# A change to a kernel

A Trainium2 kernel in raw Bass. Each change is traced through the code before it is run; then its result is given, and at the end why.

## The inputs

From the reference program:

~~~python
D_MODEL = 2048
BATCH = 1
SEQ = 256
DEPTH = 2
N_META = 16
HEAD_DIM = 64
SSM_WIDTH = D_MODEL // 2
SSM_GROUP = 16
SSM_GROUPS = SSM_WIDTH // SSM_GROUP
SSM_STATE = 64
FOX_WIDTH = D_MODEL // 4
FOX_HEADS = FOX_WIDTH // HEAD_DIM
DSA_WIDTH = D_MODEL - SSM_WIDTH - FOX_WIDTH
DSA_HEADS = DSA_WIDTH // HEAD_DIM
KV_RANK = D_MODEL // 16
IDX_HEADS = 16
IDX_DIM = 64
TOPK_MAX = 256
ROPE_THETA = 500000.0
ROT_DIM = HEAD_DIM // 4
D_FF = 11 * D_MODEL // 4
CONV_WIDTH = 3
Q_BLOCK = 128
LN_EPS = 1e-5
RMS_EPS = 1e-6
NEG_INF = -1e30
DT_MIN = 0.001
DT_MAX = 0.1
ALPHA = (2.0 * DEPTH) ** 0.25
BETA = (8.0 * DEPTH) ** -0.25
IN_SPLITS = (SSM_WIDTH, FOX_WIDTH, FOX_WIDTH, FOX_WIDTH, FOX_HEADS, DSA_WIDTH, KV_RANK,
             IDX_HEADS * IDX_DIM, IDX_DIM, IDX_HEADS)
IN_WIDTH = sum(IN_SPLITS)
SPLIT_POINTS = tuple(int(s) for s in np.cumsum(IN_SPLITS)[:-1])
GROUP_SPLIT_POINTS = (SSM_WIDTH, SSM_WIDTH + FOX_WIDTH)
kernel_name = 'hybrid_s5_fox_dsa_trunk'
~~~

The reference program's inputs, by name, type and shape:

~~~text
x: float32 [1, 256, 2048]
meta_tokens: float32 [16, 2048]
ln_in_g: float32 [2048]
ln_in_b: float32 [2048]
w_in: float32 [2, 2048, 4312]
ssm_lam_re: float32 [2, 64, 64]
ssm_lam_im: float32 [2, 64, 64]
ssm_log_dt: float32 [2, 64]
ssm_b_re: float32 [2, 64, 64, 16]
ssm_b_im: float32 [2, 64, 64, 16]
ssm_c_re: float32 [2, 64, 16, 64]
ssm_c_im: float32 [2, 64, 16, 64]
ssm_d: float32 [2, 1024]
ssm_glu_w: float32 [2, 1024, 1024]
ssm_glu_b: float32 [2, 1024]
fox_f_bias: float32 [2, 8]
kv_norm_g: float32 [2, 128]
w_kv_up: float32 [2, 128, 1024]
mix_norm_g: float32 [2, 2048]
w_out: float32 [2, 2048, 2048]
ln1_g: float32 [2, 2048]
ln1_b: float32 [2, 2048]
w_up: float32 [2, 2048, 11264]
conv_w: float32 [2, 3, 11264]
conv_b: float32 [2, 11264]
w_down: float32 [2, 5632, 2048]
ln2_g: float32 [2, 2048]
ln2_b: float32 [2, 2048]
~~~

## The kernel

This version passes the check below. Parts that the changes do not touch are left out, as marked.

~~~python
from contextlib import ExitStack
import concourse.bass as bass
import numpy as np
from concourse import mybir
F32 = mybir.dt.float32
F32R = mybir.dt.float32r
ALU = mybir.AluOpType
ACT = mybir.ActivationFunctionType
AX_X = mybir.AxisListType.X
P = 128
D_MODEL, SEQ, N_META, DEPTH = 2048, 256, 16, 2
NT = SEQ + N_META
HEAD = 64
SSM_W, GROUP, STATE = D_MODEL // 2, 16, 64
HEADS = 8
# ... lines 16 to 20 left out
LN_EPS, RMS_EPS = 1e-5, 1e-6
# ... lines 22 to 24 left out
SCALE = HEAD ** -0.5
TWO_PI_LOW = 6.283185
ROUND = 12582912.0
DT = D_MODEL // P
FT = D_FF // P
UT = SSM_W // P
ST = SSM_W // GROUP * STATE // P
MASK_T = 96
QT = [(s, min(MASK_T, NT - s)) for s in range(0, NT, MASK_T)]
# ... lines 34 to 42 stand in the diff
def first_block(layer, phase):
    names = list(PHASES)
    return layer * BLOCKS_PER_LAYER + sum(PHASES[n][0] * PHASES[n][1] for n in names[:names.index(phase)])
def first_group(layer, phase):
    names = list(PHASES)
    return layer * GROUPS_PER_LAYER + sum(PHASES[n][0] for n in names[:names.index(phase)])
# ... lines 49 to 67 stand in the diff
PIVOT = 3 * DT // 4
LAST_T0 = (N_META - 2, N_META)
UNITS = 2 * HEADS * NQ
S_BANKS = (4, 5, 3)
# ... lines 72 to 78 stand in the diff
for _name, _cols in (("ident", P), ("ones", P), ("perm", P), ("rope_c", NT), ("rope_s", NT), ("time", NT),
                     ("causal", MASK_T), ("sel", 2 * HEADS), ("later", NT // 2)):
# ... lines 81 to 85 left out
for _name, _cols in (("ln_in_g", DT), ("ln_in_b", DT), ("ln1_g", DEPTH * DT), ("ln1_b", DEPTH * DT),
# ... lines 87 to 89 left out
                     ("lam_re", DEPTH * ST), ("lam_im", DEPTH * ST), ("log_dt", DEPTH * ST)):
# ... lines 91 to 98 stand in the diff
            return ctx.enter_context(nc.semaphore(name))
# ... lines 100 to 113 left out
        ones, _ = place("ones_p", [P, P])
        rstd, _ = place("rstd", [P, NT])
# ... lines 116 to 124 left out
        w_lo, e = place("w_lo", [P, SLOTS, KB, 2 * P], F32R, at=e)
# ... lines 126 to 132 left out
        proj, e = place("proj", [P, 36, NT], at=high)
        kv, e = place("kv", [P, 8, NT], at=e)
        y_lo = [place("gated_lo", [P, UT, NT], F32R, at=e)[0], place("attended_lo", [P, UT, NT], F32R, at=high)[0]]
        in_lo = [place("in_lo_a", [P, SLOTS // 2, KB, 2 * P], F32R, at=e)[0]]
        yssm, e = place("yssm", [P, UT, NT], at=e)
        gated_w = [place(f"gated_w{b}", [P, KB, 2 * P], F32R, at=a)[0] for b, a in enumerate(
            (high + 4 * NT * IQ0, high + 4 * NT * IQ0 + 4 * KB * 2 * P, high + 4 * NT * FV0, e))]
# ... lines 140 to 144 left out
        sel_r, e = place("sel_r", [P, 2 * HEADS], F32R, at=e)
# ... lines 146 to 149 left out
        gate_sq, _ = place("gate_sq", [P, UT, NT], at=e - UT * NT * 4)
        work, e2 = place("work", [P, 2, NQ, NT], at=e)
        probs, e2 = place("probs", [P, 3, NT], at=e2)
        pt, e2 = place("pt", [P, 2, NQ, MASK_T], at=e2)
# ... lines 154 to 157 left out
        stat, e = place("stat", [P, 5, 8], at=e)
# ... lines 159 to 161 left out
        y_hi, e = place("y_hi", [P, DT, NT], F32R, at=y_at)
# ... lines 163 to 182 left out
        cum, e = place("cum", [P, NT], F32R, at=max(e, y_at + UT * NT * 4))
        assert y_at + UT * NT * 4 <= e - NT * 4 and e <= end, (e, end)
        ps = ctx.enter_context(nc.psum_tensor("ps", [P, 8, 512], F32))
        def const(name, rows=P, cols=None):
            at, n = CONST[name]
            return cst[0:rows, at:at + (cols or n)]
# ... lines 189 to 195 stand in the diff
            return slice(4 * c, 4 * c + 4) if c < PIVOT // 4 else slice(PIVOT + 2 * c - 6, PIVOT + 2 * c - 4)
        def norm_base(n):
            return 5 * n - 1 if n else 0
# ... lines 199 to 207 stand in the diff
        w_loaded = [sem(f"w_loaded{s}") for s in range(SLOTS)]
        block_used = sem("block_used")
        hi_made, in_lo_made, lo_made = sem("hi_made"), sem("in_lo_made"), sem("lo_made")
        psum_free = sem("psum_free")
# ... lines 212 to 222 left out
        p_made, p_read, s_made, y_mm, y_read = (sem(n) for n in ("p_made", "p_read", "s_made", "y_mm", "y_read"))
        gelu_made, sig_made, glu_made, glu_sq, glu_ms, glu_sd, ymul = (sem(n) for n in (
            "gelu_made", "sig_made", "glu_made", "glu_sq", "glu_ms", "glu_sd", "ymul"))
        glu_summed = sem("glu_summed")
        rot_made, roped = sem("rot_made"), sem("roped")
# ... lines 228 to 233 left out
        score_made, max_made, prob_made, ptr_made, pt_made, o_made, den_made, o_read = (sem(n) for n in (
            "score_made", "max_made", "prob_made", "ptr_made", "pt_made", "o_made", "den_made", "o_read"))
        ysq, ysd, ynorm, yt_mm, yt_made = (sem(n) for n in ("ysq", "ysd", "ynorm", "yt_mm", "yt_made"))
        yhi_made, ylo_made = sem("yhi_made"), sem("ylo_made")
# ... lines 238 to 243 left out
        def _(sp):
            for c in range(4):
                sp.dma_start(h[:, 4 * c:4 * c + 4, :], x[:, 4 * c:4 * c + 4, :]).then_inc(x_loaded[c], 16)
            sp.dma_start(par[:, :], params).then_inc(par_loaded, 16)
# ... lines 248 to 258 stand in the diff
                            sp.wait_ge(free, it * SLOTS + (count + b + 1))
                            sp.dma_start(raw[:, b, :, :], src).then_inc(w_loaded[b], 16)
# ... lines 261 to 278 left out
        def _(pe):
            def products(l, phase, rhs, ready, t0=0):
# ... lines 281 to 283 left out
                with pe.Fori(0, groups // body) as it:
                    for g in range(body):
                        pe.wait_ge(psum_free, it * body + g0 + g + 1)
                        for b in range(blocks):
                            n = g * blocks + b
                            slot = (b0 + n) % SLOTS
                            pe.wait_ge(lo_made, it * (body * blocks) + (s0 + n + 1))
                            split_block(phase, slot, b, 2 * (g % 2), blocks * KB, rhs, ready if g == 0 else None, t0)
                        if phase != "up" and g == 2:
                            pe.wait_ge(h_summed, it * body + (PIVOT // 2 * (2 * l + (phase == "down")) + 2))
# ... lines 294 to 313 stand in the diff
                for k in range(DT):
                    if k % 4 == 0:
                        pe.wait_ge(x_loaded[k // 4], 16)
                    mm = pe.matmul(ps[:, 4, 0:NT], ones[:, :], h[:, k, :], start=k == 0, stop=k == DT - 1)
                mm.then_inc(mean_made, 1)
# ... lines 319 to 343 left out
            def chunk_kernel(l, m):
                pe.wait_ge(cap_made, l * UT + m + 1)
                pe.wait_ge(p_read, l * UT + m + 1)
                for c in range(2):
                    for e in range(4):
                        mm = pe.matmul(ps[32 * e:32 * e + 32, 6, 0:P], abp[:, CH - 1, c, e, :],
                                       cap[:, m % 2, c, e, 0:CH, :].rearrange("p k q -> p (k q)"), start=c == 0, stop=c == 1)
                mm.then_inc(k_mm, 1)
            def chunk_sums(l, m):
                pe.wait_ge(abt_made, l * UT + m + 1)
                if m:
                    pe.wait_ge(y_read, l * UT + m)
                step = 2 * m + 1
                made = [r for s in range(step) for r in ROPE_STEPS.get(s, ())] + list(ROPE_STEPS.get(step, ()))[0:1]
                if made:
                    pe.wait_ge(roped, l * ROPES + max(made) + 1)
                if step > MS_STEP:
                    pe.wait_ge(ckv_sd, l + 1)
                done = [t for s in range(step) for t in KV_STEPS.get(s, ())] + list(KV_STEPS.get(step, ()))[0:1]
                if done:
                    pe.wait_ge(kv_made, l * 8 + max(done) + 1)
                for c in range(2):
                    for s in range(CH):
                        for e in range(4):
                            rows = slice(32 * e, 32 * e + 32)
                            mm = pe.matmul(ps[:, 4 + e, c * NJ:c * NJ + NJ], abt[rows, s, c, :],
                                           proj[rows, U0 + m, s * NJ:s * NJ + NJ], start=s == 0, stop=s == CH - 1)
                mm.then_inc(p_made, 1)
            def chunk_outputs(l, m):
# ... lines 373 to 377 left out
                for r in range(CH):
                    for c in range(2):
                        for e in range(4):
# ... lines 381 to 392 stand in the diff
                if half < len(ropes):
# ... lines 394 to 428 stand in the diff
                ke = qs + qn
                b = slice(64 * (hd % 2), 64 * (hd % 2) + 64)
                s = ps[0:qn, S_BANKS[n % 3], 0:ke]
                if n >= 3:
# ... lines 433 to 439 stand in the diff
                                   start=False, stop=True)
                else:
                    pe.matmul(s, proj[b, DQ0 + hd // 2, qs:ke], kv[b, hd // 2, 0:ke], start=True, stop=False)
                    mm = pe.matmul(s, ident_r[0:qn, 0:qn], dsa_bias[0:qn, q, 0:ke], start=False, stop=True)
                mm.then_inc(score_made, 1)
# ... lines 445 to 455 left out
            def weighted_values(l, n):
# ... lines 457 to 465 left out
                mm.then_inc(o_made, 1)
            def transpose_values(l):
# ... lines 468 to 474 stand in the diff
                    mm.then_inc(vt_made, 1)
# ... lines 476 to 494 left out
            def output_transposes(l, kind, q):
# ... lines 496 to 503 left out
                mm.then_inc(yt_mm, 1)
            pe.wait_ge(ones_made, 1)
# ... lines 506 to 544 stand in the diff
                mm.then_inc(iwt_made, 1)
                transpose_values(l)
                pe.wait_ge(iw_made, l + 1)
                for g in range(4):
# ... lines 549 to 552 left out
                    if g == 0:
                        pe.wait_ge(v_made, 6 * (l + 1))
                        pe.wait_ge(gelu_made, l + 1)
# ... lines 556 to 558 left out
                pe.wait_ge(psum_free, first_group(l, "glu") + 4 + 2)
# ... lines 560 to 567 stand in the diff
                        weighted_values(l, n - 3)
                    if n == GATE_NORM:
                        pe.wait_ge(glu_summed, l + 1)
                        for j in range(2):
                            mm = pe.matmul(ps[:, 0, 0:NT], ones[:, :], gate_sq[:, 6 + j, :], start=j == 0, stop=j == 1)
# ... lines 573 to 580 stand in the diff
                products(l, "out", lambda k: (y_hi[:, UT + k, :], y_lo[1][:, k, :]), lambda k: (ylo_made, 4 * l + k // 4 + 3))
                pe.wait_ge(psum_free, first_group(l, "out") + 8 + 2)
# ... lines 583 to 589 left out
        def _(act):
            def cast(l, phase, n, loop=0):
                b = first_block(l, phase) + n
                slot = b % SLOTS
                act.wait_ge(w_loaded[slot], loop * (16 // SLOTS) + (b // SLOTS + 1) * 16)
                if b >= SLOTS:
                    act.wait_ge(block_used, loop + (b - SLOTS + 1))
                act.activation(w_hi[:, slot, :, :], raw[:, slot, :, :], ACT.Copy).then_inc(hi_made, 1)
# ... lines 598 to 625 left out
            for l in range(DEPTH):
# ... lines 627 to 635 left out
                def read_group(g):
                    act.wait_ge(block_used, first_block(l, "in") + 4 * (g + 1))
                    bank = 2 * (g % 2)
                    dst, src = proj[:, 2 * g:2 * g + 2, :], ps[:, bank:bank + 2, 0:NT]
                    if g < UT // 2:
                        dst = dst.rearrange("p m (r j) -> p m r j", r=CH)
                        src = src.rearrange("p m (j r) -> p m r j", r=CH)
# ... lines 643 to 649 stand in the diff
# ... lines 650 to 668 left out
                def read_outputs(m):
                    act.wait_ge(y_mm, l * UT + m + 1)
# ... lines 671 to 678 stand in the diff
                    if step == STEPS - 1:
                        act.wait_ge(y_read, UT * (l + 1))
                        act.activation(proj[:, 0:UT, :], proj[:, 0:UT, :], ACT.Gelu_apprx_tanh).then_inc(gelu_made, 1)
                    if step == MS_STEP + 1:
                        act.wait_ge(ckv_ms, l + 1)
                        act.activation(rstd[:, :], ps[:, 7, 0:NT], ACT.Sqrt, bias=RMS_EPS, scale=1.0 / KV_RANK).then_inc(ckv_sd, 1)
                    if step == GATE_STEP:
# ... lines 686 to 688 left out
                        act.activation(fgate[:, 1, :], fgate[:, 1, :], ACT.Ln, bias=1.0).then_inc(f_ln, 1)
                    kvs = KV_STEPS.get(step, ())
                    for i in range(4):
                        if i % 2 == 0 and kvs:
                            t = kvs[i // 2]
                            act.wait_ge(kv_mm, l * 8 + t + 1)
# ... lines 695 to 707 stand in the diff
                            read_transposes(m)
                for n in range(6):
                    kn = QT[n % NQ][1]
                    act.wait_ge(vt_made, 6 * l + n + 1)
                    act.activation(v_tok[0:kn, n // NQ, n % NQ, :], ps[0:kn, V_BANKS[n], :], ACT.Copy).then_inc(v_made, 1)
                def gate_out(g):
                    if g < 4:
                        act.wait_ge(block_used, first_block(l, "glu") + 2 * (g + 1))
# ... lines 716 to 740 left out
                def output_deviations(kind):
                    act.wait_ge(ysq, 6 * l + NQ * (kind + 1))
                    for q in range(NQ):
                        n = NQ * kind + q
                        qn = QT[q][1]
                        act.activation(stat[0:qn, 4, n:n + 1], stat[0:qn, 3, n:n + 1], ACT.Sqrt, bias=RMS_EPS,
                                       scale=1.0 / 512).then_inc(ysd, 1)
                def high_part(c):
                    if c < 2:
                        act.wait_ge(ymul, 2 * l + c + 1)
                    else:
# ... lines 752 to 757 stand in the diff
                        act.wait_ge(max_made, l * UNITS + n + 1)
# ... lines 759 to 766 stand in the diff
                        qn = QT[q][1]
                        act.wait_ge(den_made, l * UNITS + m + 1)
                        act.wait_ge(o_made, l * UNITS + m + 1)
                        act.activation(y_tok[0:qn, kind, q, hd * HEAD:(hd + 1) * HEAD], ps[0:qn, 7, 0:HEAD], ACT.Copy,
                                       scale=stat[0:qn, 2, m % 4:m % 4 + 1]).then_inc(o_read, 1)
                    if n == GATE_NORM + 2:
                        act.wait_ge(glu_ms, l + 1)
# ... lines 774 to 781 stand in the diff
# ... lines 782 to 836 left out
        def _(dve):
            steps = {"n": 0}
            def mark(ins):
                steps["n"] += 1
                ins.then_inc(dve_step, 1)
                return steps["n"]
            def after(n=None):
                dve.wait_ge(dve_step, steps["n"] if n is None else n)
            def spread(ap, n):
                return ap.unsqueeze(1).to_broadcast([ap.shape[0], n, ap.shape[1]])
            def low_part(l, phase, n, loop=0):
                b = first_block(l, phase) + n
                slot = b % SLOTS
                dve.wait_ge(hi_made, loop + (first_split(l, phase) + n + 1))
                dve.tensor_tensor(w_low(phase, slot), raw[:, slot, :, :], w_hi[:, slot, :, :].bitcast(F32),
                                  ALU.subtract).then_inc(in_lo_made if phase == "in" else lo_made, 1)
# ... lines 853 to 923 left out
            def residual(l, phase, g):
                blocks = PHASES[phase][1]
                bank = 0 if phase == "gated" else 2 * (g % 2)
                dve.wait_ge(block_used, first_block(l, phase) + blocks * (g + 1))
                h2, acc = h[:, 2 * g:2 * g + 2, :], ps[:, bank:bank + 2, 0:NT]
                if phase == "out":
                    dve.tensor_tensor(h2, h2, acc, ALU.add).then_inc(psum_free, 1)
                    dve.wait_ge(psum_free, first_group(l, phase) + g + 3)
                else:
                    dve.scalar_tensor_tensor(out=h2, in0=x_lo[:, 2 * g:2 * g + 2, :].bitcast(F32), scalar=ALPHA,
                                             in1=acc, op0=ALU.mult, op1=ALU.add).then_inc(psum_free, 1)
                    dve.wait_ge(psum_free, first_group(l, phase) + g + 3)
                    mark(dve.scalar_tensor_tensor(out=h2, in0=x_hi[:, 2 * g:2 * g + 2, :].bitcast(F32), scalar=ALPHA, in1=h2,
                                                  op0=ALU.mult, op1=ALU.add))
                if g < PIVOT // 2 and phase != "gated":
                    after()
                    n = PIVOT // 2 * (2 * l + (phase == "down")) + g
                    if g == 2:
                        dve.wait_ge(pivot_made, 2 * (2 * l + (phase == "down")) + 1)
                    if g == 0:
                        dve.tensor_copy(hsum[:, :, :], h2).then_inc(h_summed, 1)
                    else:
                        dve.wait_ge(h_summed, n)
                        dve.tensor_tensor(hsum[:, :, :], hsum[:, :, :], h2, ALU.add).then_inc(h_summed, 1)
# ... lines 948 to 1036 left out
            for l in range(DEPTH):
# ... lines 1038 to 1107 left out
                def rope(r):
                    dve.wait_ge(rot_made, l * ROPES + r + 1)
                    mark(dve.tensor_tensor(side[:, 0, :], ps[:, rope_bank(r), 0:NT], const("rope_s"), ALU.mult))
                    mark(dve.tensor_tensor(rope_tile(r), rope_tile(r), const("rope_c"), ALU.mult))
                    after()
                    dve.tensor_tensor(rope_tile(r), rope_tile(r), side[:, 0, :], ALU.add).then_inc(roped, 1)
                def side_work(step, half):
# ... lines 1115 to 1132 left out
                        mark(dve.tensor_copy(sel_r[:, :], const("sel")))
# ... lines 1134 to 1136 left out
                    if step == GATE_STEP and half == 1:
# ... lines 1138 to 1141 left out
                        after()
# ... lines 1143 to 1187 stand in the diff
                                             ALU.mult)
# ... lines 1189 to 1250 left out
                def low_y(c):
                    dve.wait_ge(yhi_made, 4 * l + c + 1)
# ... lines 1253 to 1276 stand in the diff
                        mark(dve.tensor_tensor(gate_sq[:, 4:8, :], gate_sq[:, 4:8, :], gate_sq[:, 0:4, :], ALU.add))
                        after()
                        dve.tensor_tensor(gate_sq[:, 6:8, :], gate_sq[:, 6:8, :], gate_sq[:, 4:6, :], ALU.add).then_inc(glu_summed, 1)
# ... lines 1280 to 1287 left out
                    if GATE_NORM + 4 <= n < GATE_NORM + 8:
# ... lines 1289 to 1291 left out
                        if k % 4 == 3:
# ... lines 1293 to 1303 stand in the diff
                        output_read(0, n - FOX_NORM - 9)
# ... lines 1305 to 1377 left out
def blocks_of(w):
    k, m = w.shape
    return w.reshape(k // (KB * P), KB, P, m // (2 * P), 2 * P).transpose(3, 0, 2, 1, 4).reshape(-1, P, KB * 2 * P)
def constants():
# ... lines 1382 to 1388 left out
    perm = np.zeros((P, P))
# ... lines 1390 to 1402 left out
    put("causal", np.where(np.arange(MASK_T)[None, :] <= np.arange(MASK_T)[:, None], 0.0, NEG))
# ... lines 1404 to 1410 stand in the diff
    z = np.zeros
    x = feature_major(np.concatenate([i["meta_tokens"], i["x"][0]], 0))
    stream = []
    for l in range(DEPTH):
        w = i["w_in"][l]
# ... lines 1416 to 1423 stand in the diff
        stream.append(blocks_of(i["w_down"][l]))
# ... lines 1425 to 1458 left out
~~~

## The check

Each version is built for the chip and then run in the instruction-level simulator with its race detector on. The run must end, and the outputs must be finite and agree with the reference within bounds. A version can fail by a data race, a semaphore race, a deadlock, NaN or inf, wrong values, a read of memory that it has not written, or a refusal by the build. The simulator fills memory that was never written with NaN and refuses most reads of bytes that still belong to an earlier tile.

## Change 1, to the kernel above

~~~diff
--- before.py
+++ after.py
@@ -34,9 +34,9 @@
 NQ = len(QT)
 KB = 4
 SLOTS = 4
-PHASES = {"in": (17, DT // KB, 1), "glu": (4, UT // KB, 4), "gated": (8, UT // KB, 4),
+PHASES = {"in": (15, DT // KB, 1), "glu": (4, UT // KB, 4), "late": (2, DT // KB, 2), "gated": (8, UT // KB, 4),
           "out": (8, UT // KB, 4), "up": (FT, DT // KB, 2), "down": (8, FT // KB, 4)}
-SPLIT = ("in", "gated", "out", "up", "down")
+SPLIT = ("in", "late", "gated", "out", "up", "down")
 BLOCKS_PER_LAYER = sum(g * b for g, b, _ in PHASES.values())
 GROUPS_PER_LAYER = sum(g for g, _, _ in PHASES.values())
 SPLIT_PER_LAYER = sum(PHASES[p][0] * PHASES[p][1] for p in SPLIT)
@@ -49,19 +49,26 @@
 def first_split(layer, phase):
     return layer * SPLIT_PER_LAYER + sum(PHASES[n][0] * PHASES[n][1] for n in SPLIT[:SPLIT.index(phase)])
 def first_low(layer, phase):
-    mine = ("in",) if phase == "in" else ("gated", "out", "up", "down")
+    mine = ("in",) if phase == "in" else ("late", "gated", "out", "up", "down")
     size = {p: PHASES[p][0] * PHASES[p][1] for p in mine}
     return layer * sum(size.values()) + sum(size[p] for p in mine[:mine.index(phase)])
-U0, CKV, FFIW, IQ0, DQ0, FK0, FV0, FQ0, IK, PADT = 0, 8, 9, 10, 18, 22, 26, 30, 34, 35
+U0, CKV, FFIW, IQ0, FK0, FV0, FQ0, DQ0, IK, PADT = 0, 8, 9, 10, 18, 22, 26, 30, 34, 35
 CH = 4
 NJ = NT // CH
 PW = CH + 1
 GROUPS_IN = PHASES["in"][0]
-STEPS = GROUPS_IN + 1
-ROPE_STEPS = {5: (0,), 6: (1, 2), 7: (3, 4), 8: (5, 6), 9: (7, 8), 10: (9, 10), 11: (11, 12), 16: (13, 14), 17: (15, 16)}
+BLOCKS_IN = 4 * GROUPS_IN
+STEPS = 2 * UT + 1
+def blocks_at(step, pos):
+    n = 4 + 7 * (step // 2) + 4 * (step % 2) + pos
+    return [n] if n < BLOCKS_IN and not (step % 2 and pos == 3) else []
+def groups_before(step):
+    return max(0, (4 + 7 * (step // 2) + 4 * (step % 2)) // 4)
+ROPE_STEPS = {6: (0,), 7: (1, 2), 8: (3, 4), 9: (5, 6), 10: (7, 8), 15: (9, 10), 16: (11, 12)}
 ROPES = 17
-MS_STEP = 5
-KV_STEPS = {12: (0, 1), 13: (2, 3), 14: (4, 5), 15: (6, 7)}
+LATE_ROPES = {9: 13, 10: 14, 17: 15, 18: 16}
+MS_STEP = 6
+KV_STEPS = {11: (0, 1), 12: (2, 3), 13: (4, 5), 14: (6, 7)}
 GATE_STEP = 8
 IN_BLOCKS = PHASES["in"][0] * PHASES["in"][1]
 CHUNKS = DT // 2
@@ -72,7 +79,7 @@
 V_BANKS = (4, 5, 3, 0, 1, 7)
 Y_BANKS = (2, 2, 2, 4, 5, 6)
 GATE_NORM = 3
-GATED_FROM = 14
+GATED_FROM = 16
 FOX_NORM = UNITS // 2 + 3
 CONST = {}
 _at = 0
@@ -91,8 +98,8 @@
     PARAM[_name] = (_at, _cols)
     _at += _cols
 PARAM_COLS = _at
-def gated_blocks(n):
-    return [j for j in range(16) if j * (UNITS - 1 - GATED_FROM) // 16 == n - GATED_FROM]
+def sums_before(step, half):
+    return min(UT, step // 2 + (half if step % 2 else 0))
 def hybrid_trunk(nc, x, stream, consts, params, ssm_b, ssm_c, w_kv, out):
     with ExitStack() as ctx:
         def sem(name):
@@ -189,7 +196,7 @@
         def rope_tile(r):
             if r < 9:
                 return proj[:, IQ0 + r - 1 if r else IK, :]
-            return proj[:, DQ0 + r - 9, :] if r < 13 else kv[:, r - 13, :]
+            return kv[:, r - 9, :] if r < 13 else proj[:, DQ0 + r - 13, :]
         def squares_of(n):
             return (sq_down if n % 2 == 0 else sq_out) if n else sq_first
         def chunk(c):
@@ -199,9 +206,9 @@
         def w_low(phase, slot):
             if phase == "in":
                 return in_lo[slot // 2][:, slot % 2, :, :]
-            return gated_w[slot][:, :, :] if phase == "gated" else w_lo[:, slot, :, :]
+            return gated_w[slot][:, :, :] if phase in ("late", "gated") else w_lo[:, slot, :, :]
         def rope_bank(r):
-            return 2 if r == ROPES - 1 else 7
+            return 2 if r >= 12 else 7
         def param(name, at, n=1, rows=P):
             o = PARAM[name][0] + at
             return par[0:rows, o:o + n]
@@ -248,11 +255,11 @@
             for b in range(SLOTS):
                 sp.dma_start(raw[:, b, :, :], stream[b].rearrange("p (k m) -> p k m", k=KB)).then_inc(w_loaded[b], 16)
             for l in range(DEPTH):
-                mixer, gates, ffn = (first_block(l, p) + SLOTS for p in ("in", "glu", "gated"))
+                mixer, gates, ffn = (first_block(l, p) + SLOTS for p in ("in", "glu", "late"))
                 end_at = min(first_block(l + 1, "in") + SLOTS, DEPTH * BLOCKS_PER_LAYER)
                 for first, last, free, count in ((mixer, gates, in_lo_made, first_low(l, "in")),
                                                  (gates, ffn, block_used, gates - SLOTS),
-                                                 (ffn, end_at, lo_made, first_low(l, "gated"))):
+                                                 (ffn, end_at, lo_made, first_low(l, "late"))):
                     with sp.Fori(0, (last - first) // SLOTS) as it:
                         for b in range(SLOTS):
                             src = stream[bass.ds(it * SLOTS + (first + b), 1), :, :].rearrange("a p (k m) -> p (a k) m", k=KB)
@@ -294,20 +301,21 @@
                             for k in range(2):
                                 mm = pe.matmul(ps[:, 4, 0:NT], ones[:, :], hsum[:, k, :], start=k == 0, stop=k == 1)
                             mm.then_inc(pivot_made, 1)
-            def split_block(phase, slot, b, bank, tiles, rhs, ready=None, t0=0):
+            def split_block(phase, slot, b, bank, tiles, rhs, ready=None, t0=0, part=range(KB)):
                 lo_w = w_low(phase, slot)
-                for kk in range(KB):
+                for kk in part:
                     k = b * KB + kk
                     if ready and k % 2 == 0:
                         pe.wait_ge(*ready(k))
-                    hi, lo = (part[:, t0:NT] for part in rhs(k))
+                    hi, lo = (x[:, t0:NT] for x in rhs(k))
                     for j in range(2):
                         acc = ps[:, bank + j, t0:NT]
                         cols = slice(j * P, j * P + P)
                         pe.matmul(acc, lo_w[:, kk, cols], hi, start=k == 0, stop=False)
                         pe.matmul(acc, w_hi[:, slot, kk, cols], lo, start=False, stop=False)
                         mm = pe.matmul(acc, w_hi[:, slot, kk, cols], hi, start=False, stop=k == tiles - 1)
-                mm.then_inc(block_used, 1)
+                if KB - 1 in part:
+                    mm.then_inc(block_used, 1)
             def x_parts(k):
                 return x_hi[:, k, :], x_lo[:, k, :]
             def first_norm_sums():
@@ -381,12 +389,13 @@
                             mm = pe.matmul(ps[32 * e:32 * e + 32, 6, r * NJ + 1:r * NJ + NJ], cap[:, m % 2, c, e, r + 1, :],
                                            states[:, e, c, 0:NJ - 1], start=False, stop=r == CH - 1 and c == 1)
                 mm.then_inc(y_mm, 1)
-            def in_blocks(l, g, blocks):
-                if blocks[0] == 0:
-                    pe.wait_ge(psum_free, first_group(l, "in") + g + 1)
-                for b in blocks:
-                    pe.wait_ge(in_lo_made, first_low(l, "in") + 4 * g + b + 1)
-                    split_block("in", (first_block(l, "in") + 4 * g + b) % SLOTS, b, 2 * (g % 2), DT, x_parts,
+            def in_blocks(l, blocks):
+                for n in blocks:
+                    g, b = n // 4, n % 4
+                    if b == 0:
+                        pe.wait_ge(psum_free, first_group(l, "in") + g + 1)
+                    pe.wait_ge(in_lo_made, first_low(l, "in") + n + 1)
+                    split_block("in", (first_block(l, "in") + n) % SLOTS, b, 2 * (g % 2), DT, x_parts,
                                 (lambda k: (xlo_made, CHUNKS * 2 * l + k // 2 + 1)) if g == 0 else None)
             def side_products(l, step, half):
                 ropes, kvs = ROPE_STEPS.get(step, ()), KV_STEPS.get(step, ())
@@ -394,35 +403,43 @@
                     r = ropes[half]
                     if r == 1:
                         pe.wait_ge(ckv_sd, l + 1)
-                    elif r == 13:
+                    elif r == 9:
                         pe.wait_ge(kv_made, 8 * (l + 1))
-                    if step % 2 and half and step // 2 < UT:
-                        pe.wait_ge(p_read, l * UT + step // 2 + 1)
-                    if l * ROPES + r and r < ROPES - 1:
+                    pe.wait_ge(p_read, l * UT + sums_before(step, half))
+                    if l * ROPES + r and r < 12:
                         pe.wait_ge(roped, l * ROPES + r)
                     pe.matmul(ps[:, rope_bank(r), 0:NT], const("perm"), rope_tile(r), start=True, stop=True).then_inc(rot_made, 1)
                 if step == MS_STEP and half == 1:
-                    pe.wait_ge(p_read, l * UT + step // 2 + 1)
+                    pe.wait_ge(p_read, l * UT + sums_before(step, half))
                     pe.wait_ge(roped, l * ROPES + 1)
                     pe.wait_ge(ckv_sq, l + 1)
                     pe.matmul(ps[:, 7, 0:NT], ones[:, :], side[:, 1, :], start=True, stop=True).then_inc(ckv_ms, 1)
                 if half < len(kvs):
                     t = kvs[half]
-                    pe.wait_ge(roped, l * ROPES + 13)
+                    pe.wait_ge(roped, l * ROPES + 9)
                     pe.wait_ge(ckv_normed, l + 1)
-                    if step % 2 and half:
-                        pe.wait_ge(p_read, l * UT + step // 2 + 1)
+                    pe.wait_ge(p_read, l * UT + sums_before(step, half))
                     if l * 8 + t:
                         pe.wait_ge(kv_made, l * 8 + t)
                     pe.matmul(ps[:, 7, 0:NT], wkv[:, t * P:(t + 1) * P], proj[:, PADT, :],
                               start=True, stop=True).then_inc(kv_mm, 1)
-            def gated_block(l, n):
-                g, b = n // 2, n % 2
-                if b == 0:
+            def late_half(l, n):
+                g, b = n // 8, n // 2 % 4
+                if n % 8 == 0:
+                    pe.wait_ge(psum_free, first_group(l, "late") + g + 2)
+                pe.wait_ge(lo_made, first_low(l, "late") + n // 2 + 1)
+                split_block("late", (first_block(l, "late") + n // 2) % SLOTS, b, 0, DT, x_parts, part=range(2 * (n % 2), 2 * (n % 2) + 2))
+            def gated_half(l, n):
+                g, b = n // 4, n // 2 % 2
+                if n % 4 == 0:
                     pe.wait_ge(psum_free, first_group(l, "gated") + g + 2)
-                pe.wait_ge(lo_made, first_low(l, "gated") + n + 1)
-                split_block("gated", (first_block(l, "gated") + n) % SLOTS, b, 0, UT, lambda k: (y_hi[:, k, :], y_lo[0][:, k, :]),
-                            (lambda k: (ylo_made, 4 * l + k // 4 + 1)) if n < 2 else None)
+                pe.wait_ge(lo_made, first_low(l, "gated") + n // 2 + 1)
+                split_block("gated", (first_block(l, "gated") + n // 2) % SLOTS, b, 0, UT, lambda k: (y_hi[:, k, :], y_lo[0][:, k, :]),
+                            (lambda k: (ylo_made, 4 * l + k // 4 + 1)) if n < 4 else None, part=range(2 * (n % 2), 2 * (n % 2) + 2))
+            def late_rope(l, r):
+                pe.wait_ge(roped, l * ROPES + r)
+                pe.wait_ge(psum_free, first_group(l, "late") + (r - 13) // 2 + 1 + 2)
+                pe.matmul(ps[:, rope_bank(r), 0:NT], const("perm"), rope_tile(r), start=True, stop=True).then_inc(rot_made, 1)
             def scores(l, n):
                 kind, hd, q = n // (HEADS * NQ), n // NQ % HEADS, n % NQ
                 qs, qn = QT[q]
@@ -433,7 +450,6 @@
                     pe.wait_ge(prob_made, l * 48 + n - 2)
                 if kind == 0:
                     pe.matmul(s, proj[b, FQ0 + hd // 2, qs:ke], proj[b, FK0 + hd // 2, 0:ke], start=True, stop=False)
-                    pe.matmul(s, cum[:, qs:ke], sel_r[:, hd:hd + 1].to_broadcast([P, ke]), start=False, stop=False)
                     pe.matmul(s, sel_r[:, HEADS + hd:HEADS + hd + 1].to_broadcast([P, qn]), cum[:, 0:ke],
                               start=False, stop=False)
                     mm = pe.matmul(s[:, qs:ke], ident_r[0:qn, 0:qn], causal_r[0:qn, 0:qn],
@@ -468,7 +484,7 @@
                 for n in range(2 * NQ):
                     ks, kn = QT[n % NQ]
                     if n == NQ:
-                        pe.wait_ge(roped, ROPES * (l + 1))
+                        pe.wait_ge(roped, ROPES * l + 13)
                     for t in range(4):
                         src = proj[:, FV0 + t, ks:ks + kn] if n < NQ else kv[:, 4 + t, ks:ks + kn]
                         mm = pe.transpose(ps[0:kn, V_BANKS[n], t * P:t * P + P], src, const("ident"))
@@ -506,39 +522,29 @@
             first_norm_sums()
             for l in range(DEPTH):
                 ln = 2 * l + 1
-                in_blocks(l, 0, range(4))
+                in_blocks(l, range(4))
                 pe.wait_ge(mix_loaded, 64 * (l + 1))
                 for step in range(STEPS):
-                    more = step + 1 < GROUPS_IN
                     m = step // 2
-                    pe.wait_ge(psum_free, first_group(l, "in") + max(step - 1, 0) + 1 + 2)
+                    pe.wait_ge(psum_free, first_group(l, "in") + groups_before(step - 1) + 2)
                     side_products(l, step, 0)
                     if step % 2 == 0:
-                        if more:
-                            in_blocks(l, step + 1, (0, 1))
+                        in_blocks(l, blocks_at(step, 0) + blocks_at(step, 1))
                         if 1 <= m <= UT:
                             chunk_outputs(l, m - 1)
-                        if more:
-                            in_blocks(l, step + 1, (2,))
+                        in_blocks(l, blocks_at(step, 2))
                         side_products(l, step, 1)
-                        if more:
-                            in_blocks(l, step + 1, (3,))
+                        in_blocks(l, blocks_at(step, 3))
                         if m < UT:
                             decay_transposes(l, m)
                     else:
-                        if more:
-                            in_blocks(l, step + 1, (0,))
-                        if m < UT:
-                            chunk_sums(l, m)
-                        if more:
-                            in_blocks(l, step + 1, (1,))
-                        if m < UT:
-                            chunk_kernel(l, m)
-                        if more:
-                            in_blocks(l, step + 1, (2,))
+                        in_blocks(l, blocks_at(step, 0))
+                        chunk_sums(l, m)
+                        in_blocks(l, blocks_at(step, 1))
+                        chunk_kernel(l, m)
+                        in_blocks(l, blocks_at(step, 2))
                         side_products(l, step, 1)
-                        if more:
-                            in_blocks(l, step + 1, (3,))
+                pe.wait_ge(psum_free, first_group(l, "in") + GROUPS_IN + 2)
                 pe.wait_ge(y_read, UT * (l + 1))
                 for q, (qs, qn) in enumerate(QT):
                     mm = pe.transpose(ps[0:qn, 6, 32 * q:32 * q + 24], proj[0:24, FFIW, qs:qs + qn], const("ident", 24, 24))
@@ -560,8 +566,15 @@
                 for n in range(UNITS + 3):
                     if n == UNITS // 2:
                         pe.wait_ge(bias_made, l + 1)
+                        pe.wait_ge(roped, ROPES * (l + 1))
                     if n < UNITS:
                         scores(l, n)
+                    if n < GATED_FROM:
+                        late_half(l, n)
+                    elif n < UNITS:
+                        gated_half(l, n - GATED_FROM)
+                    if n in LATE_ROPES:
+                        late_rope(l, LATE_ROPES[n])
                     if 2 <= n < UNITS + 2:
                         prob_transposes(l, n - 2)
                     if n >= 3:
@@ -573,8 +586,6 @@
                         mm.then_inc(glu_ms, 1)
                     if FOX_NORM + 8 <= n < FOX_NORM + 11:
                         output_transposes(l, 0, n - FOX_NORM - 8)
-                    for j in gated_blocks(n):
-                        gated_block(l, j)
                 for q in range(NQ):
                     output_transposes(l, 1, q)
                 pe.wait_ge(psum_free, first_group(l, "out") + 2)
@@ -643,7 +654,7 @@
                     if 2 * g == CKV:
                         for half in range(2):
                             act.activation(proj[64 * half:64 * half + 64, IK, :], ps[64:P, bank + 1, 0:NT], ACT.Copy)
-                    act.activation(dst, src, ACT.Copy).then_inc(psum_free, 1)
+                    act.activation(dst, src, ACT.Copy, scale=SCALE if FQ0 <= 2 * g < FQ0 + 4 else 1.0).then_inc(psum_free, 1)
                 def wave_table(m):
                     n = l * UT + m
                     act.wait_ge(turns_made, n + 1)
@@ -671,8 +682,8 @@
                     act.activation(proj[:, U0 + m, :].rearrange("p (j r) -> p r j", r=CH), ps[:, 6, 0:NT].rearrange("p (r j) -> p r j", r=CH),
                                    ACT.Copy).then_inc(y_read, 1)
                 cast(l, "in", 5)
+                cast(l, "in", 6)
                 read_group(0)
-                cast(l, "in", 6)
                 cast(l, "in", 7)
                 for step in range(STEPS):
                     m = step // 2
@@ -695,13 +706,13 @@
                             act.activation(kv[:, t, :], ps[:, 7, 0:NT], ACT.Copy).then_inc(kv_made, 1)
                         if i == 2 and step % 2 == 0 and 1 <= m <= UT:
                             read_outputs(m - 1)
-                        if i == 3 and step % 2 == 1 and m < UT:
+                        if i == (3 if step < STEPS - 2 else 2) and step % 2 == 1 and m < UT:
                             read_kernel(m)
-                        if step + 1 < GROUPS_IN:
-                            if i == 3:
-                                read_group(step + 1)
-                            if step + 2 < GROUPS_IN:
-                                cast(l, "in", 4 * (step + 2) + i)
+                        for n in blocks_at(step, i):
+                            if n % 4 == 3:
+                                read_group(n // 4)
+                            if n + 4 < BLOCKS_IN:
+                                cast(l, "in", n + 4)
                         if i == 1 and step % 2 == 0 and m < UT:
                             wave_table(m)
                         if i == 3 and step % 2 == 0 and m < UT:
@@ -752,6 +763,14 @@
                         act.wait_ge(yt_made, 6 * l + NQ * (c - 1))
                     src = yssm[:, 4 * c:4 * c + 4, :] if c < 2 else proj[:, 4 * c - 8:4 * c - 4, :]
                     act.activation(y_hi[:, 4 * c:4 * c + 4, :], src, ACT.Copy).then_inc(yhi_made, 1)
+                def half_cast(n):
+                    if n % 2 == 0:
+                        if n < GATED_FROM:
+                            cast(l, "late", n // 2)
+                        else:
+                            cast(l, "gated", (n - GATED_FROM) // 2)
+                for n in range(4):
+                    half_cast(n)
                 for n in range(UNITS + 3):
                     if n < UNITS:
                         qs, qn = QT[n % NQ]
@@ -759,8 +778,18 @@
                         if n >= 3:
                             act.wait_ge(ptr_made, l * UNITS + n - 2)
                         act.activation(probs[0:qn, n % 3, 0:qs + qn], ps[0:qn, S_BANKS[n % 3], 0:qs + qn], ACT.Exp,
-                                       bias=stat[0:qn, 0, n % 4:n % 4 + 1], scale=SCALE,
+                                       bias=stat[0:qn, 0, n % 4:n % 4 + 1],
                                        accum_out=stat[0:qn, 1, n % 4:n % 4 + 1]).then_inc(prob_made, 1)
+                    if 2 <= n < UNITS // 2 + 2:
+                        m = n - 2
+                        q = m % NQ
+                        qn = QT[q][1]
+                        act.wait_ge(ptr_made, l * UNITS + m + 1)
+                        if m >= 2:
+                            act.wait_ge(o_made, l * UNITS + m - 1)
+                        act.activation(pt[0:MASK_T, m % 2, 0:q + 1, 0:qn],
+                                       ps[0:MASK_T, 6, 0:NQ * MASK_T].rearrange("p (c t) -> p c t", c=NQ)[:, 0:q + 1, 0:qn],
+                                       ACT.Copy).then_inc(pt_made, 1)
                     if n >= 3:
                         m = n - 3
                         kind, hd, q = m // (HEADS * NQ), m // NQ % HEADS, m % NQ
@@ -774,8 +803,12 @@
                         act.activation(rstd[:, :], ps[:, 0, 0:NT], ACT.Sqrt, bias=RMS_EPS, scale=1.0 / SSM_W).then_inc(glu_sd, 1)
                     if n in (GATE_NORM + 6, GATE_NORM + 8):
                         high_part((n - GATE_NORM - 6) // 2)
-                    for j in gated_blocks(n + 2):
-                        cast(l, "gated", j)
+                    if n in (7, 15):
+                        g = n // 8
+                        act.wait_ge(block_used, first_block(l, "late") + 4 * (g + 1))
+                        act.activation(proj[:, DQ0 + 2 * g:DQ0 + 2 * g + 2, :], ps[:, 0:2, 0:NT], ACT.Copy, scale=SCALE).then_inc(psum_free, 1)
+                    if n < UNITS - 4:
+                        half_cast(n + 4)
                     if FOX_NORM <= n < FOX_NORM + NQ:
                         output_squares(0, n - FOX_NORM)
                     if n == FOX_NORM + 4:
@@ -1143,45 +1176,41 @@
                         mark(dve.tensor_copy(cum[0:8, :], fe))
                         after()
                         dve.tensor_tensor(cum[32:40, :], fe, cum[0:8, :].bitcast(F32), ALU.subtract).then_inc(cum_made, 1)
+                def lows(step, pos):
+                    for n in blocks_at(step, pos):
+                        if n + 4 < BLOCKS_IN:
+                            low_part(l, "in", n + 4)
                 for step in range(STEPS):
                     m, live = step // 2, step // 2 < UT
-                    more = step + 2 < GROUPS_IN
                     side_work(step, 0)
                     if step % 2 == 0:
                         if live:
                             turns_of(l, m)
                             input_terms(m)
-                        if more:
-                            low_part(l, "in", 4 * (step + 2))
+                        lows(step, 0)
                         if live:
                             input_powers(l, m)
-                        if more:
-                            low_part(l, "in", 4 * (step + 2) + 1)
+                        lows(step, 1)
                         if live:
                             output_terms(l, m)
-                        if more:
-                            low_part(l, "in", 4 * (step + 2) + 2)
+                        lows(step, 2)
                         if live:
                             output_powers(l, m)
                     else:
                         if live:
                             turn_sums(l, m)
-                        if more:
-                            low_part(l, "in", 4 * (step + 2))
+                        lows(step, 0)
                         if live:
                             scan_sums(l, m)
-                        if more:
-                            low_part(l, "in", 4 * (step + 2) + 1)
+                        lows(step, 1)
                         if live:
                             turn_back()
-                        if more:
-                            low_part(l, "in", 4 * (step + 2) + 2)
+                        lows(step, 2)
                         if live:
                             make_states(l, m)
                             kernel_skip(l, m)
                     side_work(step, 1)
-                    if more:
-                        low_part(l, "in", 4 * (step + 2) + 3)
+                    lows(step, 3)
                 dve.wait_ge(iwt_made, l + 1)
                 for q, (qs, qn) in enumerate(QT):
                     last = dve.tensor_scalar(iw_tok[0:qn, q, 0:24], ps[0:qn, 6, 32 * q:32 * q + 24], IDX_HEADS ** -0.5, None,
@@ -1253,24 +1282,32 @@
                     src = yssm[:, 4 * c:4 * c + 4, :] if c < 2 else proj[:, 4 * c - 8:4 * c - 4, :]
                     dve.tensor_tensor(y_lo[c // 2][:, 4 * (c % 2):4 * (c % 2) + 4, :], src, y_hi[:, 4 * c:4 * c + 4, :].bitcast(F32),
                                       ALU.subtract).then_inc(ylo_made, 1)
+                def half_low(n):
+                    if n % 2 == 0:
+                        if n < GATED_FROM:
+                            low_part(l, "late", n // 2)
+                        else:
+                            low_part(l, "gated", (n - GATED_FROM) // 2)
+                for n in range(2):
+                    half_low(n)
                 for n in range(UNITS + 2):
                     if n < UNITS:
                         qs, qn = QT[n % NQ]
                         dve.wait_ge(score_made, l * UNITS + n + 1)
-                        mark(dve.reduce_max(stat[0:qn, 0, 4 + n % 4:5 + n % 4], ps[0:qn, S_BANKS[n % 3], 0:qs + qn], AX_X))
-                        after()
-                        dve.tensor_scalar(stat[0:qn, 0, n % 4:n % 4 + 1], stat[0:qn, 0, 4 + n % 4:5 + n % 4], -SCALE, None,
-                                          ALU.mult).then_inc(max_made, 1)
+                        dve.reduce_max(stat[0:qn, 0, n % 4:n % 4 + 1], ps[0:qn, S_BANKS[n % 3], 0:qs + qn], AX_X,
+                                       negate=True).then_inc(max_made, 1)
                     if n >= 2:
                         m = n - 2
                         q = m % NQ
                         qn = QT[q][1]
-                        dve.wait_ge(ptr_made, l * UNITS + m + 1)
-                        if m >= 2:
+                        if m >= UNITS // 2:
+                            dve.wait_ge(ptr_made, l * UNITS + m + 1)
                             dve.wait_ge(o_made, l * UNITS + m - 1)
-                        dve.tensor_copy(pt[0:MASK_T, m % 2, 0:q + 1, 0:qn],
-                                        ps[0:MASK_T, 6, 0:NQ * MASK_T].rearrange("p (c t) -> p c t", c=NQ)[:, 0:q + 1, 0:qn]
-                                        ).then_inc(pt_made, 1)
+                            dve.tensor_copy(pt[0:MASK_T, m % 2, 0:q + 1, 0:qn],
+                                            ps[0:MASK_T, 6, 0:NQ * MASK_T].rearrange("p (c t) -> p c t", c=NQ)[:, 0:q + 1, 0:qn]
+                                            ).then_inc(pt_made, 1)
+                        else:
+                            dve.wait_ge(prob_made, l * UNITS + m + 1)
                         dve.reciprocal(stat[0:qn, 2, m % 4:m % 4 + 1], stat[0:qn, 1, m % 4:m % 4 + 1]).then_inc(den_made, 1)
                     if n == 1:
                         dve.wait_ge(glu_sq, 4 * (l + 1))
@@ -1293,11 +1330,13 @@
                             last.then_inc(ymul, 1)
                     if n in (GATE_NORM + 8, GATE_NORM + 10):
                         low_y((n - GATE_NORM - 8) // 2)
-                    for j in gated_blocks(n + 1):
-                        low_part(l, "gated", j)
-                    for j in gated_blocks(n - 1):
-                        if j % 2:
-                            residual(l, "gated", j // 2)
+                    if n < UNITS - 2:
+                        half_low(n + 2)
+                    if n in LATE_ROPES:
+                        dve.wait_ge(roped, l * ROPES + LATE_ROPES[n])
+                        rope(LATE_ROPES[n])
+                    if n >= GATED_FROM and n % 4 == 3 and n < UNITS:
+                        residual(l, "gated", (n - GATED_FROM) // 4)
                     if FOX_NORM + 6 <= n < FOX_NORM + 9:
                         output_scale(0, n - FOX_NORM - 6)
                     if FOX_NORM + 9 <= n < FOX_NORM + 12:
@@ -1404,7 +1443,7 @@
     sel = np.zeros((40, 2 * HEADS))
     put("later", np.tile(np.arange(2 * NJ) % NJ > 0, (P, 1)))
     for part in (slice(0, HEADS), slice(32, 32 + HEADS)):
-        sel[part] = np.concatenate([np.eye(HEADS), -np.eye(HEADS)], 1) / SCALE
+        sel[part] = np.concatenate([np.eye(HEADS), -np.eye(HEADS)], 1)
     put("sel", sel)
     return c
 def lay_out(i):
@@ -1416,8 +1455,9 @@
         at = np.cumsum([0, 1024, 512, 512, 512, 8, 512, 128, 1024, 64, 16])
         u, fq, fk, fv, ff, dq, ckv, iq, ik, iw = (w[:, at[n]:at[n + 1]] for n in range(10))
         pad = z((D_MODEL, 64 - 24), np.float32)
-        stream.append(blocks_of(np.concatenate([u, ckv, ff, iw, pad, ik, iq, dq, fk, fv, fq], 1)))
+        stream.append(blocks_of(np.concatenate([u, ckv, ff, iw, pad, ik, iq, fk, fv, fq], 1)))
         stream.append(blocks_of(i["ssm_glu_w"][l]))
+        stream.append(blocks_of(dq))
         stream.append(blocks_of(i["w_out"][l][:SSM_W]))
         stream.append(blocks_of(i["w_out"][l][SSM_W:]))
         stream.append(blocks_of(i["w_up"][l].reshape(D_MODEL, 2, FT, P).transpose(0, 2, 1, 3).reshape(D_MODEL, -1)))
~~~

### Trace

**Step 1. The hunks in order.**
- PHASES: "in" drops to 15 groups. "late" (2 groups of 4 blocks) is inserted after "glu".
- first_low and tile indices: FK0=18, FV0=22, FQ0=26, DQ0=30.
- `blocks_at` and `groups_before` give a new schedule; ROPE_STEPS, LATE_ROPES and KV_STEPS move; GATED_FROM is 16.
- `sums_before` replaces `gated_blocks`. `rope_tile`, `w_low` (late uses `gated_w`) and `rope_bank` (2 for r >= 12) change.
- SP: the third stream loop starts at "late".
- PE: `split_block` gains `part`; in_blocks and side_products are rewritten; `late_half`, `gated_half` (banks 0, 1) and `late_rope` (bank 2) are added; the query `cum` matmul is removed; the step loop and unit loop change.
- ACT: FQ is scaled on read, cast order changes, Exp has no scale, `pt` copies are done for units 0..23, late groups are read at n=7 and n=15.
- DVE: `lows`, a negated max, the `pt` copy only from unit 24, half_low, late ropes, and residual at n%4==3.
- Host: `sel` is unscaled, `dq` forms its own stream part.

**Step 2. Block and group totals.** The blocks are 60+8+8+16+16+176+88 = 372, a multiple of four, so slots stay aligned. "late" starts at block 68, slot 0. The host order u, ckv, ff/iw/pad/ik, iq, fk, fv, fq makes 30 tiles, which are 15 groups and match the indices. `dq` is 512 columns: 2 groups of 4 blocks.

**Step 3. In schedule.** An even step 2k takes blocks 4+7k to 7+7k. The next odd step takes 8+7k to 10+7k. Trip k=0 gives 4..10, k=3 gives 25..31, k=7 gives 53..59, and step 16 gives 60, which is filtered out. Each block appears once. ACT casts n+4 after `block_used` n+1, and PE uses block n before it needs n+4, so this does not lock. Group 2 (block 8, step 1) waits for `psum_free` 3, which `read_group(0)` supplies before the steps.

**Step 4. Do ropes read loaded tiles?** Rope 0 at step 6 needs group 4, and `groups_before(5)` = 22//4 = 5, so group 4 is read. Ropes 1 and 2 at step 7 need group 5; `groups_before(6)` = 6. Ropes 7 and 8 at step 10 need group 8; `groups_before(9)` = 9. Rope 12 at step 16 uses bank 2; `groups_before(15)` = 14, so group 13, the last user of banks 2 and 3, is read. These hold.

**Step 5. Scores.** Dropping the `cum[:, qs:ke]` matmul removes a constant per query row, which the softmax cancels. FQ (`FQ0 <= 2 * g < FQ0 + 4`, g=13, 14) and DQ both carry SCALE, and `sel` loses its 1/SCALE, so Exp with scale 1 agrees. The negated max goes to `stat[.., 0, n % 4]`. Its last reader, exp n-4, is done, since scores(n) waits `prob_made` n-2, which covers unit n-3.

**Step 6. `pt` split over two engines.** Does `pt_made` meet increments in a wrong order at unit 24? DVE waits `ptr_made` 25 and `o_made` 23. The wait of `prob_transposes` that would order bank 6 after ACT's copy 23 is in left-out lines. The printed lines show no fault. Reciprocal m waits `prob_made` m+1 for m below 24 and `ptr_made` m+1 from 24; ACT issued the `y_tok` write of m-4, which reads `stat[.., 2, m % 4]`, before exp m on its strict FIFO queue. No cycle is seen: ACT's copy m at trip m+2 needs PE's transposes m at its trip m+2, and these come after scores(m+2).

**Step 7. Who else uses banks 0 and 1 during units 0..15?** `late_half` calls `split_block("late", ..., b, 0, DT, x_parts, ...)`, so the accumulators are `ps[:, 0, 0:NT]` and `ps[:, 1, 0:NT]`. Group 0 starts at n=0 (k=0, `start=k == 0`), adds two k tiles per unit, and ends at n=7 with k=15. ACT reads it in its trip n=7. So bank 0 holds an open partial sum through n=0..7.

The old schedule first touched bank 0 for gated at unit 14. The gate norm stays at `GATE_NORM = 3`. PE does there:
`mm = pe.matmul(ps[:, 0, 0:NT], ones[:, :], gate_sq[:, 6 + j, :], start=j == 0, stop=j == 1)`.
This is the same bank and the same 272 columns. At PE trip 3, late_half(3) has added k=6, 7; then this matmul with start overwrites bank 0. By the Trainium skill's PSUM page, a first matmul clears the written bits and overwrites. The sum of k=0..7 for DQ tile 30 is gone, and later halves add onto the gate sums.

**Step 8. Is the reader of the gate sums ordered against the late writes?** ACT at trip 5 waits `glu_ms` and runs `act.activation(rstd[:, :], ps[:, 0, 0:NT], ACT.Sqrt, ...)`. In that trip ACT has passed exp(5) and the copy of unit 3 (`ptr_made` 4). PE issues transposes 3 at its trip 5, after late_half(4) and late_half(5), so both have already added k=8..11 to bank 0. `rstd` is therefore wrong.

Next, PE trip 6. scores(6) waits `prob_made` 4, which is exp(3). late_half(6) waits only for `lo_made` of late block 3. DVE makes that at its trip 4 (`half_low(6)`), from ACT's cast at trip 2. There is no `psum_free` wait, since 6 % 8 is not 0. Neither PE's transposes nor weighted values of trip 5 need the Sqrt read, as the needed `pt` and `prob` increments come before it on ACT. So late_half(6) writes bank 0 with nothing ordering it after ACT's Sqrt read of bank 0: a write after read with no order, and a collision of two engines on one bank, which the same page calls an error.

**Step 9. Could an unseen line close it?** Lines around `glu_ms` are left out only inside ACT's trips and the PE helpers. A wait on `glu_sd` in scores or the late path would have to sit before late_half(6); `late_half` is fully printed and has none. Even such a wait would leave the overwritten sum of step 7.

**Step 10. Remaining places.** `gated_w[3]` lies after `yssm` and is written from DVE trip 4. What shares those bytes, possibly `gate_sq`, rests on left-out placement lines. The first IQ tiles are overwritten by the first late low part before unit 0; the index reads are also left out. Late ropes use bank 2 and wait for the group's `psum_free`: rope 13 needs first_group+3, which means group 0 is read. Gated residuals at n=19, 23, ..., 47 follow each fourth half, so eight groups fit. `half_cast` reaches 47 at trip 43.

**Step 11. Weighing.** The collision of late group 0 with the gate norm in bank 0 is certain from the printed lines. It corrupts DQ tile 30 and `rstd`, and it leaves ACT's read of bank 0 unordered with PE's late_half(6). The race detector should meet that access pair before outputs are compared. The forecast is a data race on PSUM bank 0 in the first layer, with wrong values behind it.

Verdict before the run: it fails with a data race (chance of passing: 4 in 100).

### Result

The version deadlocked.

~~~text
DeadlockException: Deadlock detected!
simulate(): machine quiescent with 55 timeline(s) still parked — deadlock:
  core 0 I-12024: parked on SemWait { wait: SyncWait { sync_type: semaphore, id: 148, ant_name: Some("y_read"), wait_mode: sem_ge_imm, wait_value: Some(8), wait_reg: None }, receive_overhead_ns: 8 }
  core 0 I-15379: parked on SemWait { wait: SyncWait { sync_type: semaphore, id: 171, ant_name: Some("iwt_made"), wait_mode: sem_ge_imm, wait_value: Some(1), wait_reg: None }, receive_overhead_ns: 7 }
[cut]
~~~

## Trying a fix

The message, cut after two entries, shows a wait for `y_read` 8 and one for `iwt_made` 1. `STEPS` is now 17. In ACT's step 16 the Gelu branch under `step == STEPS - 1` waits for `y_read` 8 before the `i` loop, whose `read_outputs(7)` at `i == 2` supplies the eighth increment. ACT waits for itself, PE cannot transpose `iw`, and DVE waits for `iwt_made`. The old step 17 came after that read. The shortened `STEPS` set it off. The Gelu must follow the whole loop, which also keeps 17 steps. The bank 0 overwrite of steps 7 and 8 lies behind: the gate sums need bank 2, whose next writer, `late_rope` 13, waits for a group that ACT reads after the Sqrt.

~~~diff
--- before.py
+++ after.py
@@ -583,5 +583,5 @@
                         pe.wait_ge(glu_summed, l + 1)
                         for j in range(2):
-                            mm = pe.matmul(ps[:, 0, 0:NT], ones[:, :], gate_sq[:, 6 + j, :], start=j == 0, stop=j == 1)
+                            mm = pe.matmul(ps[:, 2, 0:NT], ones[:, :], gate_sq[:, 6 + j, :], start=j == 0, stop=j == 1)
                         mm.then_inc(glu_ms, 1)
                     if FOX_NORM + 8 <= n < FOX_NORM + 11:
@@ -688,7 +688,4 @@
                 for step in range(STEPS):
                     m = step // 2
-                    if step == STEPS - 1:
-                        act.wait_ge(y_read, UT * (l + 1))
-                        act.activation(proj[:, 0:UT, :], proj[:, 0:UT, :], ACT.Gelu_apprx_tanh).then_inc(gelu_made, 1)
                     if step == MS_STEP + 1:
                         act.wait_ge(ckv_ms, l + 1)
@@ -718,4 +715,6 @@
                         if i == 3 and step % 2 == 0 and m < UT:
                             read_transposes(m)
+                act.wait_ge(y_read, UT * (l + 1))
+                act.activation(proj[:, 0:UT, :], proj[:, 0:UT, :], ACT.Gelu_apprx_tanh).then_inc(gelu_made, 1)
                 for n in range(6):
                     kn = QT[n % NQ][1]
@@ -801,5 +800,5 @@
                     if n == GATE_NORM + 2:
                         act.wait_ge(glu_ms, l + 1)
-                        act.activation(rstd[:, :], ps[:, 0, 0:NT], ACT.Sqrt, bias=RMS_EPS, scale=1.0 / SSM_W).then_inc(glu_sd, 1)
+                        act.activation(rstd[:, :], ps[:, 2, 0:NT], ACT.Sqrt, bias=RMS_EPS, scale=1.0 / SSM_W).then_inc(glu_sd, 1)
                     if n in (GATE_NORM + 6, GATE_NORM + 8):
                         high_part((n - GATE_NORM - 6) // 2)
~~~

ACT now passes step 16, reads output 7 and only then waits, so `y_read` reaches 8 and PE and DVE go on. The gate sums no longer touch the open late group, and bank 2 is free from the last glu read until the late rope at unit 9. The main risk is memory shared with `gated_w[3]`, likely `gate_sq`, now written from DVE trip 4; its placement rests on left-out lines. Passing is somewhat more likely than not. Chance of passing: 60 in 100.

The patched version passed the check.

The pass confirms that the moved wait and Gelu, together with the gate sums in bank 2, satisfy the check; the patched version was not run on a chip. The patch cures both faults with no added wait and keeps the change's 17 steps. The try is too strict in saying that the Gelu must follow the whole loop: it need only follow `read_outputs(7)`, and a place after the loop is one that does. Neither the bank 2 hunks nor the Gelu hunks were tested alone. That bank 2 is free before unit 9 rests partly on left-out lines. The feared overlap with `gated_w[3]` did not show.

## Why change 1 failed

The rule comes from the code: an ACT wait must not precede, on ACT's own in-order stream, the increment that it needs. Before change 1 `STEPS` was `GROUPS_IN + 1`, so the step count alone put the Gelu after the last `read_outputs`. On a chip the same stream would wait for ever (not run).

The second fault breaks the PSUM rule behind step 7: while a group is open and still has matmuls to add, no other group may begin with `start=True` in the same bank on the same 32-partition quadrants. Here both groups write all 128 partitions of bank 0.

The trace in hindsight. Step 1 never recorded that `STEPS` falls from 18 to 17, and no step visited the unchanged ACT line `if step == STEPS - 1:`. The "so this does not lock" of step 3 covers only the block and cast chain, and its last sentence and step 4 tested only waits for PSUM groups. Evaluating `STEPS - 1` = 16 and counting the `read_outputs` calls before it (m = 1 to 7) would have shown 7 against a wait for 8.

Steps 7 and 8 found a second fault that the printed lines support: the gate norm in bank 0 inside late group 0. The patched version does not have it, since the sums and their Sqrt use bank 2. No run showed it, because layer 0 stops before the unit loop. Step 11 is therefore false in forecasting it as the first failure.

To carry over. When a change alters a loop's trip count, evaluate every unchanged condition on its last trip, and count the increments that the waiting engine itself issues before that wait.
